# A change to a kernel

A Trainium2 kernel in raw Bass. Each change is traced through the code before it is run; then its result is given, and at the end why.

## The inputs

From the reference program:

~~~python
D_MODEL = 1024
BATCH = 1
SEQ = 128
DEPTH = 2
DEC_BATCH = 1
DEC_SEQ = 256
PAST_LEN = 128
GRID_W = 64
N_MIXERS = 2
N_LAYERS_A = (DEPTH + 1) // 2
N_LAYERS_B = DEPTH // 2
HD_A = 64
H_A = D_MODEL // (2 * HD_A)
H_B = 16
HD_B = D_MODEL // H_B
NA_KH = 8
NA_KW = 16
ROPE_BASE = 10000.0
N_GROUPS = 4
EXP_PER_GROUP = 8
N_EXPERTS = N_GROUPS * EXP_PER_GROUP
TOP_K = 2
D_EXPERT = 512
MOE_BLOCK = 128
Q_BLOCK = 128
LN_EPS = 1e-5
DEEPNORM_ALPHA = (2.0 * DEPTH) ** 0.25
DEEPNORM_BETA = (8.0 * DEPTH) ** -0.25
kernel_name = 'hybrid_diffattn_natten_hmoe_prefix_step'
_drawn_inputs = setup_inputs
def setup_inputs(seed: int = 0) -> dict:
    key = jax.random.key(seed)
    ks = jax.random.split(key, 26)
    f32 = jnp.float32
    D = D_MODEL
    def nrm(k, shape, scale):
        return jax.random.normal(k, shape, f32) * scale
    return {
        'x_prompt': nrm(ks[0], (BATCH, SEQ, D), 1.0),
        'x_sample': nrm(ks[1], (DEC_BATCH, DEC_SEQ, D), 1.0),
        'cache_a_k': nrm(ks[2], (DEC_BATCH, N_LAYERS_A, PAST_LEN, 2 * H_A, HD_A), 1.0),
        'cache_a_v': nrm(ks[3], (DEC_BATCH, N_LAYERS_A, PAST_LEN, H_A, 2 * HD_A), 1.0),
        'cache_b_k': nrm(ks[4], (DEC_BATCH, N_LAYERS_B, PAST_LEN, H_B, HD_B), 1.0),
        'cache_b_v': nrm(ks[5], (DEC_BATCH, N_LAYERS_B, PAST_LEN, H_B, HD_B), 1.0),
        'c': nrm(ks[6], (DEC_BATCH, D), 1.0),
        'c_ctx': nrm(ks[7], (D,), 1.0),
        'w_ada': nrm(ks[8], (DEPTH, D, 6 * D), 0.5 * D ** -0.5),
        'b_ada': nrm(ks[9], (DEPTH, 6 * D), 0.02),
        'ln_g': 1.0 + nrm(ks[10], (DEPTH, 2, D), 0.02),
        'ln_b': nrm(ks[11], (DEPTH, 2, D), 0.02),
        'w_qkv_a': nrm(ks[12], (N_LAYERS_A, D, 3 * D), D ** -0.5),
        'lam_a': nrm(ks[13], (N_LAYERS_A, 4, HD_A), 0.1),
        'subln_a': 1.0 + nrm(ks[14], (N_LAYERS_A, 2 * HD_A), 0.02),
        'w_o_a': nrm(ks[15], (N_LAYERS_A, D, D), DEEPNORM_BETA * D ** -0.5),
        'w_qkv_b': nrm(ks[16], (N_LAYERS_B, D, 3 * D), D ** -0.5),
        'rpb_b': nrm(ks[17], (N_LAYERS_B, H_B, 2 * NA_KH - 1, 2 * NA_KW - 1), 0.02),
        'w_o_b': nrm(ks[18], (N_LAYERS_B, D, D), DEEPNORM_BETA * D ** -0.5),
        'w_rg': nrm(ks[19], (DEPTH, D, N_GROUPS), D ** -0.5),
        'b_rg': nrm(ks[20], (DEPTH, N_GROUPS), 0.01),
        'w_re': nrm(ks[21], (DEPTH, D, N_EXPERTS), D ** -0.5),
        'b_re': nrm(ks[22], (DEPTH, N_EXPERTS), 0.01),
        'w_gate': nrm(ks[23], (DEPTH, N_EXPERTS, D, D_EXPERT), D ** -0.5),
        'w_up': nrm(ks[24], (DEPTH, N_EXPERTS, D, D_EXPERT), D ** -0.5),
        'w_down': nrm(ks[25], (DEPTH, N_EXPERTS, D_EXPERT, D), DEEPNORM_BETA * D_EXPERT ** -0.5),
    }
def setup_inputs(seed=0):
    import zlib
    import numpy as np
    out = dict(_drawn_inputs(seed))
    spreads = {}
    factors = {'cache_b_k': 6.238,
     'cache_b_v': 5.197,
     'lam_a': 8.0,
     'subln_a': 31.501,
     'rpb_b': 200.0,
     'b_rg': 54.463,
     'b_re': 64.0}
    for name, (base, spread) in spreads.items():
        noise = np.random.default_rng([zlib.crc32(name.encode()), seed]).standard_normal(out[name].shape)
        drawn = base * np.exp(spread * noise) if base else spread * noise
        out[name] = jnp.asarray(drawn.astype(out[name].dtype))
    for name, factor in factors.items():
        out[name] = (out[name] * factor).astype(out[name].dtype)
    return out
~~~

## The kernel

This version passes the check below. Parts that the changes do not touch are left out, as marked.

~~~python
from contextlib import ExitStack
import math
import numpy as np
import concourse.bass as bass
from concourse import mybir
P = 128
D = 1024
KD = D // P
NT = 3
LAYERS = 2
HEADS = 16
HD = 64
PAIRS = HEADS // 2
NE = 32
# ... lines 15 to 18 left out
BLK = 64
NB = (NT * P * TOPK + NE * (BLK - 1)) // BLK
NBX = NB + 2
RING = 6
GU, DN = 4, 2
POOL_CHUNKS = (3, 5)
CH = 2048
# ... lines 26 to 30 left out
ALPHA = (2.0 * LAYERS) ** 0.25
# ... lines 32 to 41 left out
C_ID, C_II, C_FLIP, C_TRI, C_ONE, C_IOTA, C_TOK, C_ROPE, C_WIN, C_ZERO, C_THR = np.cumsum(
    [0, P, BLK, P, P, P, P, NT, 2 * 2 * 32, GRID_W, P]).tolist()
C_N = C_THR + 8
# ... lines 45 to 47 left out
def constants():
# ... lines 49 to 54 left out
    c[:, C_ONE:C_ONE + P] = 1.0
# ... lines 56 to 70 left out
def backbone_kernel(nc, x_prompt, x_sample, cache_a_k, cache_a_v, cache_b_k, cache_b_v, c, c_ctx,
                    w_ada, b_ada, ln_g, ln_b, w_qkv_a, lam_a, subln_a, w_o_a, w_qkv_b, rpb_b, w_o_b,
# ... lines 73 to 75 left out
    with ctx:
        def sb(name, shape, dt=F32):
            return ctx.enter_context(nc.sbuf_tensor(name, shape, dt))
        def overlay(tensors):
            with ExitStack() as s:
                return [s.enter_context(nc.sbuf_tensor(n, shape, dt)) for n, shape, dt in tensors]
        def sem(name):
            return ctx.enter_context(nc.semaphore(name))
        def sem2(name):
            return [sem(f"{name}_{l}") for l in range(LAYERS)]
        cst = sb("cst", [P, C_N])
        x = sb("x", [P, NT, D])
        raw = sb("raw", [P, RING, CH])
        modb = sb("modb", [P, 4, D])
        wr = sb("wr", [P, LAYERS, KD, NG + NE])
        br = sb("br", [P, LAYERS, NG + NE])
        condr = sb("condr", [P, 2, KD])
        cond = sb("cond", [P, KD, 2])
        lamb = sb("lamb", [P, 4 * HD])
        lam = sb("lam", [P, 4])
        subg = sb("subg", [P, P])
        negm = sb("negm", [P, 2, 2])
        sums = sb("sums", [P, 2, 2])
        rsum = sb("rsum", [P, 2 * HEADS])
        st = sb("st", [P, 2, 6])
        mv = sb("mv", [P, NT, 2])
# ... lines 102 to 107 stand in the diff
        idy = sb("idy", [BLK, 1], I32)
# ... lines 109 to 121 stand in the diff
            ("gsb", [P, DE], F32), ("usb", [P, DE], F32), ("sg", [P, 4 * BLK], F32), ("hm", [P, 4 * BLK], F32),
            ("yl", [BLK, D], F32), ("yo", [BLK, D], F32)])
        sb("small_region", [P, 6144])
# ... lines 125 to 131 left out
        ypair = qkv[:, :, :].rearrange("p t n -> p (t n)").rearrange("p (s d) -> p s d", d=D)
        hank = o[:, :, :].rearrange("p t n -> p (t n)")
        ps_t = ctx.enter_context(nc.psum_tensor("ps", [P, 8 * 512], F32))
        ps = ps_t[:, :].rearrange("p (b n) -> p b n", b=8)
        def tile_ps(t):
            return ps_t[:, 1024 * t:1024 * (t + 1)]
        ident = cst[:, C_ID:C_ID + P]
        ident64 = cst[0:BLK, C_ID:C_ID + BLK]
        stack2 = cst[:, C_II:C_II + BLK]
        ones = cst[:, C_ONE:C_ONE + P]
        tri = cst[:, C_TRI:C_TRI + P]
        mdram = nc.dram_tensor("mdram", (LAYERS, 2, 6 * D), F32).ap()
        xmod = nc.dram_tensor("xmod", (NT * P, D), F32).ap()
        ybuf = nc.dram_tensor("ybuf", (TOPK * NT * P + BLK, D), F32).ap()
        bpad = nc.dram_tensor("bpad", (2, HEADS * BM, P), F32).ap()
        ld_small = sem("ld_small")
        ld_bada = sem("ld_bada")
        st_land = [sem(f"st_land{i}") for i in range(RING)]
# ... lines 150 to 156 stand in the diff
        hank_ld, flip_done, flip_used = sem("hank_ld"), sem("flip_done"), sem("flip_used")
        out_done = sem("out_done")
        ctx_ld = sem2("ctx_ld")
        h_rdy, hT_ps, hT_rdy = sem2("h_rdy"), sem2("hT_ps"), sem2("hT_rdy")
        qkv_done, qkv_ev = sem2("qkv_done"), sem2("qkv_ev")
        roped = sem("roped")
        qk_ps, qT_ev, kT_ev = sem2("qk_ps"), sem2("qT_ev"), sem2("kT_ev")
        sc_done, negm_rdy, exp_done, comb_done = sem2("sc_done"), sem2("negm_rdy"), sem2("exp_done"), sem2("comb_done")
        pT_done, pT_ev, pv_done, o_ev, o_rdy = sem2("pT_done"), sem2("pT_ev"), sem2("pv_done"), sem2("o_ev"), sem2("o_rdy")
        oT_ps, oT_rdy = sem2("oT_ps"), sem2("oT_rdy")
        xm_rdy, xmod_w, xT_ps, xT_rdy = sem2("xm_rdy"), sem2("xmod_w"), sem2("xT_ps"), sem2("xT_rdy")
        rt_pe, rt_dve, rt_act = sem2("rt_pe"), sem2("rt_dve"), sem2("rt_act")
        tab_rdy, tok_rdy = sem2("tab_rdy"), sem2("tok_rdy")
        moe_land = [[sem(f"moe_land{l}_{i}") for i in range(RING)] for l in range(LAYERS)]
        gu_high, gu_used, dn_high, dn_used = sem2("gu_high"), sem2("gu_used"), sem2("dn_high"), sem2("dn_used")
        gu_rest, up_rest, dn_rest, dn2_rest = sem2("gu_rest"), sem2("up_rest"), sem2("dn_rest"), sem2("dn2_rest")
        idx_rdy, idy_rdy, gath, xg_used = sem2("idx_rdy"), sem2("idy_rdy"), sem2("gath"), sem2("xg_used")
        xsh_rdy, xsl_rdy = sem2("xsh_rdy"), sem2("xsl_rdy")
        g_rdy, u_rdy, gut_done, sg_rdy, hm_rdy = sem2("g_rdy"), sem2("u_rdy"), sem2("gut_done"), sem2("sg_rdy"), sem2("hm_rdy")
# ... lines 176 to 188 stand in the diff
            return eng.value_load(tabi[0:1, bass.ds(col, 1)] if not isinstance(col, int) else tabi[0:1, col:col + 1],
                                  min_val=lo, max_val=hi)
        def wait_apart(eng, step, s, value):
# ... lines 192 to 201 left out
        def rests(eng, unit, l, b, ordn, chunks):
            for s in chunks:
# ... lines 204 to 206 left out
                unit.tensor_tensor(wl[:, s, :], raw[:, s, :], wh[:, s, :].bitcast(F32), ALU.subtract)\
                    .then_inc((gu_rest, gu_rest, gu_rest, up_rest, dn_rest, dn2_rest)[s][l], 1)
        block = ctx.enter_context(nc.Block())
        @block.sync
        def _(sp):
            def taken(l, s, i):
# ... lines 213 to 236 stand in the diff
                k = 0
                for cidx, nk in enumerate(WO_K):
                    n = WO0[l] + cidx
                    sp.wait_ge(st_free, n + 1)
# ... lines 241 to 253 stand in the diff
                        src = w[l, bass.ds(e, 1)]
                        kk = KD if s < GU else 4
                        part = kk // 2
                        src = src.rearrange("a (p k) n -> p (a k) n", k=kk)[:, part * (s % 2):part * (s % 2 + 1), :]
                        sp.dma_start(raw[:, s, :].rearrange("p (k n) -> p k n", k=part), src).then_inc(moe_land[l][s], 16)
                load(0, range(GU))
                with sp.Fori(1, n_act) as i:
                    load(i, range(2))
# ... lines 262 to 267 stand in the diff
                pool.dma_start(bpad[hf], consts[0:HEADS * BM, C_ZERO:C_ZERO + P]).then_inc(pad_zero, 16)
            pool.wait_ge(pad_zero, 32)
            for hf in range(2):
                pool.dma_start(bpad[hf].rearrange("(h m) n -> h m n", m=BM)[:, :, 48:48 + 2 * NA_KW - 1],
                               rpb_b[0, :, 5 - hf:5 - hf + BM, :]).then_inc(pad_done, 16)
            def rows(l, cnd, vec):
                return mdram[l, cnd:cnd + 1, vec * D:(vec + 1) * D].to_broadcast([P, D])
# ... lines 275 to 277 left out
                        pool.dma_start(modb[:, 2 * cnd + i, :], rows(l, cnd, vec)).then_inc(mod_ld, 16)
            def load_ln(l, stage):
                for cnd in range(2):
# ... lines 281 to 291 stand in the diff
                pool.dma_start(kctx[:, :], ck[0, 0].rearrange("t h d -> t (h d)")).then_inc(ctx_ld[l], 16)
                pool.dma_start(vctx[:, :], cv[0, 0].rearrange("t h d -> t (h d)")).then_inc(ctx_ld[l], 16)
                if l == 1:
                    for r in range(2):
                        if r:
                            pool.wait_ge(flip_done, 6)
                        for hf in range(2):
                            src = bass.AP(tensor=bpad.tensor, offset=(hf * HEADS * BM + r * 8 * BM) * P,
# ... lines 300 to 305 left out
                nk, nv = ((new_a_k, new_a_v), (new_b_k, new_b_v))[l]
                pool.wait_ge(qkv_ev[l], 6)
                pool.dma_start(nk[0, 0].rearrange("t h d -> t (h d)"), qkv[:, 0, D:2 * D]).then_inc(out_done, 16)
# ... lines 309 to 314 stand in the diff
                pool.wait_ge(xm_rdy[l], NT)
                pool.dma_start(xmod.rearrange("(t p) d -> p t d", p=P), qkv[:, :, 0:D]).then_inc(xmod_w[l], 16)
                pool.wait_ge(tok_rdy[l], 1)
# ... lines 318 to 321 left out
                def gather(b):
                    pool.tensor_copy(idx[:, :], toki[:, bass.ds(b, 1)] if not isinstance(b, int) else toki[:, b:b + 1])\
                        .then_inc(idx_rdy[l], 1)
                    wait_apart(pool, pool_steps, idx_rdy[l], b + 1)
                    pool.indirect_dma_start(out=xg[:, :], out_offset=None, in_=xmod,
                                            in_offset=bass.IndirectOffsetOnAxis(ap=idx[:, 0:1], axis=0))\
                        .then_inc(gath[l], 16)
                def store(b):
                    wait_apart(pool, pool_steps, yo_rdy[l], b + 2)
                    pool.tensor_copy(idy[:, :], rowi[:, bass.ds(b, 1)]).then_inc(idy_rdy[l], 1)
                    wait_apart(pool, pool_steps, idy_rdy[l], b + 1)
                    pool.indirect_dma_start(out=ybuf, out_offset=bass.IndirectOffsetOnAxis(ap=idy[:, 0:1], axis=0),
# ... lines 334 to 354 left out
                with pool.Fori(1, n_blk) as b:
# ... lines 356 to 361 left out
                wait_apart(pool, pool_steps, y_wr[l], n_blk * 16)
                load_ln(l, 1)
                pool.dma_start(ypair[:, 0:2 * NT, :], ybuf[0:2 * NT * P, :].rearrange("(s p) d -> p s d", p=P))\
# ... lines 365 to 370 stand in the diff
                pool.wait_ge(x_rdy[1], t + 1)
                dst = y_prompt[0] if t == 0 else y_sample[0, (t - 1) * P:t * P, :]
                pool.dma_start(dst, x[:, t, :]).then_inc(out_done, 16)
            pool.wait_ge(out_done, 16 * (4 + NT))
        @block.scalar
        def _(act):
# ... lines 377 to 380 left out
                small += 16
            load(condr[:, 0, :], c_ctx.rearrange("(p k) -> p k", k=KD))
            load(condr[:, 1, :], c[0].rearrange("(p k) -> p k", k=KD))
# ... lines 384 to 391 stand in the diff
                load(wr[:, l, :, 0:NG], w_rg[l].rearrange("(p k) n -> p k n", k=KD))
                load(wr[:, l, :, NG:], w_re[l].rearrange("(p k) n -> p k n", k=KD))
                load(br[:, l, 0:NG], b_rg[l:l + 1, :].to_broadcast([P, NG]))
                load(br[:, l, NG:], b_re[l:l + 1, :].to_broadcast([P, NE]))
            load(lamb[:, :], lam_a.rearrange("a f d -> a (f d)").to_broadcast([P, 4 * HD]))
            load(subg[:, :], subln_a.to_broadcast([P, P]))
            act.wait_ge(lam_rdy, 1)
            act.activation(lam[:, 2:4], lam[:, 0:2], ACT.Exp).then_inc(lam_rdy, 1)
            def take_transposed(dst, done, ready):
                for t in range(NT):
# ... lines 402 to 407 stand in the diff
                    for t in range(NT):
                        if t < NT - 1:
                            act.wait_ge(qkv_done[l], 2 * g + t + 1)
                        else:
                            act.wait_ge(st_free, RING + QKV0[l] + 4 * (g + 1))
                        act.activation(qkv[:, t, g * D:(g + 1) * D], tile_ps(t), ACT.Copy).then_inc(qkv_ev[l], 1)
                for j in range(PAIRS):
                    act.wait_ge(qk_ps[l], 2 * j + 1)
                    act.activation(qT[:, j, :], ps[:, 4 + 2 * (j % 2), 0:NT * P], ACT.Copy).then_inc(qT_ev[l], 1)
                def exps(u):
# ... lines 418 to 423 left out
                    for h in range(2):
                        src = ps[:, 2 * (u % 2) + h, 0:n] if l == 0 else s_sb[:, h, 0:n]
                        ins = act.activation(e[:, h, 0:n], src, ACT.Exp, bias=negm[:, u % 2, h:h + 1],
                                             scale=SCALE if l == 0 else 1.0, accum_out=sums[:, u % 2, h:h + 1])
                    ins.then_inc(exp_done[l], 1)
                def take_pT(u):
# ... lines 430 to 433 left out
                    if l == 0:
                        act.activation(probT[:, 0, 0:n], ps[:, 4 + u % 2, 0:n], ACT.Copy).then_inc(pT_ev[l], 1)
                    else:
                        act.activation(probT[:, :, 0:n], ps[:, 4:6, 0:n], ACT.Copy).then_inc(pT_ev[l], 1)
                def take_o(u):
                    if l == 0 and u % PAIRS == PAIRS - 1:
                        act.wait_ge(pv_done[l], u + 1)
                        act.activation(o[:, u // PAIRS, :], tile_ps(3), ACT.Copy).then_inc(o_ev[l], 1)
                exps(0)
                exps(1)
                for u in range(UNITS):
                    take_pT(u)
                    if u + 2 < UNITS:
# ... lines 447 to 453 stand in the diff
                act.wait_ge(tab_rdy[l], 1)
                n_blk = table(act, T_NBLK, 12, NB)
                def split_high(b, ordn, chunks):
                    for s in chunks:
# ... lines 458 to 460 left out
                        act.activation(wh[:, s, :], raw[:, s, :], ACT.Copy).then_inc(gu_high[l] if s < GU else dn_high[l], 1)
                def x_high(b):
                    act.wait_ge(xg_used[l], b + 1)
                    act.activation(xs[:, :, 0:BLK], ps[:, 0, :].rearrange("p (k n) -> p k n", k=KD), ACT.Copy)\
                        .then_inc(xsh_rdy[l], 1)
                def hidden(b):
# ... lines 467 to 471 left out
                    act.activation(hs[:, :, 0:BLK], hm[:, :].rearrange("p (k n) -> p k n", k=4), ACT.Copy)\
                        .then_inc(hh_rdy[l], 1)
                def body(b):
# ... lines 475 to 478 left out
                    act.activation(gsb[:, :], ps[:, 1, :], ACT.Copy).then_inc(g_rdy[l], 1)
# ... lines 480 to 493 left out
                    act.activation(usb[:, :], ps[:, 2, :], ACT.Copy).then_inc(u_rdy[l], 1)
# ... lines 495 to 501 left out
                    with act.If(first_next > 0):
                        split_high(b + 1, ord_next, range(2, GU))
# ... lines 504 to 530 stand in the diff
                    for k in range(KD):
                        ins = nc.tensor.transpose(tile_ps(t)[:, k * P:(k + 1) * P],
                                                  src(t).rearrange("p (c k) -> p k c", k=KD)[:, k, :], ident)
                    ins.then_inc(done, 1)
            def project(lhs, nk, k0, slot, last, tile_done):
                for kk in range(nk):
                    k = k0 + kk
                    for t in range(NT):
                        for hf in range(2):
                            ins = mm(ps[:, 2 * t + hf, :], lhs[:, k, t * P:(t + 1) * P],
                                     raw[:, slot, kk * D + hf * 512:kk * D + (hf + 1) * 512],
                                     start=(k == 0), stop=(k == KD - 1))
                        if tile_done is not None and last and kk == nk - 1 and t < NT - 1:
                            ins.then_inc(tile_done, 1)
                ins.then_inc(st_free, 1)
            for l in range(LAYERS):
                transpose_tiles(lambda t: qkv[:, t, 0:D], h_rdy[l], hT_ps[l])
                pe.wait_ge(hT_rdy[l], NT)
                for g in range(3):
                    if g:
                        pe.wait_ge(qkv_ev[l], 3 * g)
                    for ck in range(4):
                        n = QKV0[l] + 4 * g + ck
                        wait_chunk(pe, n)
                        project(hT, 2, 2 * ck, n % RING, ck == 3, qkv_done[l])
                    if l == 1 and g < 2:
                        pe.wait_ge(hank_ld, 32 * (g + 1))
                        for i in range(6):
# ... lines 559 to 561 left out
                            mm(ps[:, 6 + f % 2, :], cst[:, C_FLIP:C_FLIP + P], hank[:, i * 512:(i + 1) * 512],
# ... lines 563 to 569 left out
                for j in range(PAIRS):
# ... lines 571 to 574 left out
                    for t in range(NT):
                        ins = nc.tensor.transpose(ps[:, bq, t * P:(t + 1) * P], qkv[:, t, j * P:(j + 1) * P], ident)
                    ins.then_inc(qk_ps[l], 1)
                    kin = [qkv[:, 0, D + j * P:D + (j + 1) * P], kctx[:, j * P:(j + 1) * P],
                           qkv[:, 1, D + j * P:D + (j + 1) * P], qkv[:, 2, D + j * P:D + (j + 1) * P]]
                    for i in range(4):
                        ins = nc.tensor.transpose(ps[:, bk, i * P:(i + 1) * P], kin[i], ident)
                    ins.then_inc(qk_ps[l], 1)
                pe.wait_ge(qT_ev[l], PAIRS)
                pe.wait_ge(kT_ev[l], PAIRS)
                def values(t, i, lo, hi):
                    if t == 0:
                        return qkv[:, 0, 2 * D + lo:2 * D + hi]
                    return vctx[:, lo:hi] if i == 0 else qkv[:, i, 2 * D + lo:2 * D + hi]
                maps = 1 if l == 0 else 2
                def scores(u):
# ... lines 591 to 593 left out
                    for h in range(2):
                        ins = mm(ps[:, 2 * (u % 2) + h, 0:keys[t]],
                                 qT[HD * h:HD * (h + 1), j, t * P:(t + 1) * P],
                                 kT[HD * h:HD * (h + 1), j, key0[t]:key0[t] + keys[t]], start=True, stop=True)
                    ins.then_inc(sc_done[l], 1)
                def transpose_prob(u):
# ... lines 600 to 603 left out
                    for h in range(maps):
                        for i in range(nk):
                            ins = nc.tensor.transpose(ps[:, 4 + (u % 2 if l == 0 else h), i * P:(i + 1) * P],
                                                      prob[u % 2][:, h, i * P:(i + 1) * P], ident)
                    ins.then_inc(pT_done[l], 1)
                def attend(u):
# ... lines 610 to 615 left out
                    for h in range(maps):
                        lo = j * P + h * w
                        for i in range(nk):
                            ins = mm(tile_ps(3)[:, lo:lo + w], probT[:, h, i * P:(i + 1) * P], values(t, i, lo, lo + w),
                                     start=(i == 0), stop=(i == nk - 1))
                    ins.then_inc(pv_done[l], 1)
# ... lines 622 to 630 left out
                k = 0
                for cidx, nk in enumerate(WO_K):
                    n = WO0[l] + cidx
# ... lines 634 to 639 stand in the diff
                for t in range(NT):
                    for k in range(KD):
# ... lines 642 to 647 stand in the diff
                    for i in range(t + 1):
                        mm(ps[:, 7, t * NE:(t + 1) * NE], tri if i == t else ones, a_all[:, i, :],
                           start=(i == 0), stop=(i == t))
                for t in range(NT):
                    ins = mm(ps[0:NE, 5, 0:1], a_all[:, t, :], ones[:, 0:1], start=(t == 0), stop=(t == NT - 1))
                ins.then_inc(rt_pe[l], 1)
                pe.wait_ge(rt_dve[l], 3)
                mm(ps[0:NE, 4, 0:2], tri[0:NE, 0:NE], rt[0:NE, 600:602], start=True, stop=True)
                mm(ps[:, 3, 0:NE], rt[0:NE, 640:768], tri[0:NE, 0:NE], start=True, stop=True).then_inc(rt_pe[l], 1)
                pe.wait_ge(rt_dve[l], 4)
                mm(ps[0:1, 2, T_LIST:T_LIST + NE], cst[0:NE, C_TOK:C_TOK + 1], rt[0:NE, 800:832], start=True, stop=True)
                mm(ps[0:1, 2, T_ORD:T_ORD + 48], rt[0:NE, 605:606], rt[0:NE, 832:880], start=True, stop=True)
                mm(ps[0:1, 2, T_FIRST:T_FIRST + 48], rt[0:NE, 601:602], rt[0:NE, 880:928], start=True, stop=True)
                mm(ps[0:1, 2, T_NACT:T_NACT + 1], rt[0:NE, 601:602], ones[0:NE, 0:1], start=True, stop=True)
                mm(ps[0:1, 2, T_NBLK:T_NBLK + 1], rt[0:NE, 600:601], ones[0:NE, 0:1], start=True, stop=True)\
                    .then_inc(rt_pe[l], 1)
                pe.wait_ge(rt_dve[l], 5)
                for i in range(2 * NT):
                    ins = mm(ps[0:BLK, 1, 0:NBX], rt[:, 1200 + i * BLK:1200 + (i + 1) * BLK],
                             rt[:, 1600 + i * NBX:1600 + (i + 1) * NBX], start=(i == 0), stop=(i == 2 * NT - 1))
                ins.then_inc(rt_pe[l], 1)
# ... lines 669 to 671 left out
                def transpose_x(b):
                    wait_apart(pe, pe_steps, gath[l], (b + 1) * 16)
                    for k in range(KD):
                        ins = nc.tensor.transpose(ps[:, 0, k * BLK:(k + 1) * BLK],
                                                  xg[:, :].rearrange("p (c k) -> p k c", k=KD)[:, k, :], ident64)
                    ins.then_inc(xg_used[l], 1)
                def gate_or_up(b, ordn, i):
                    for s in range(2 * i, 2 * i + 2):
# ... lines 680 to 683 left out
                        for kk in range(4):
                            k = 4 * (s % 2) + kk
                            for part in (wh, wl):
                                ins = mm(ps[:, 1 + i, :], xs[:, k, :], part[:, s, kk * 512:(kk + 1) * 512],
                                         start=(k == 0 and part is wh), stop=(k == KD - 1 and part is wl))
                        ins.then_inc(gu_used[l], 1)
                def down(b, ordn):
# ... lines 691 to 693 left out
                    for s in range(GU, RING):
                        pe.wait_ge(*high(l, s, ordn))
                        pe.wait_ge(*rest(l, s, ordn))
                        for jj in range(2):
                            j = 2 * (s - GU) + jj
                            for hf in range(2):
                                for part in (wh, wl):
                                    ins = mm(ps[:, 5 + hf, :], hs[:, j, :],
                                             part[:, s, jj * D + hf * 512:jj * D + (hf + 1) * 512],
                                             start=(j == 0 and part is wh), stop=(j == 3 and part is wl))
                        ins.then_inc(dn_used[l], 1)
                def body(b):
# ... lines 706 to 713 left out
                    for i, (src, ready) in enumerate(((gsb, g_rdy), (usb, u_rdy))):
# ... lines 715 to 717 left out
                        for j in range(4):
                            ins = mm(ps[:, 3 + i, j * BLK:(j + 1) * BLK],
                                     src[:, :].rearrange("p (c j) -> p j c", j=4)[:, j, :], stack2, start=True, stop=True)
# ... lines 721 to 732 stand in the diff
            def chain(ins):
                dve.drain()
                return ins
            dve.sem_inc(ada_evac, 3)
            for l in range(LAYERS):
                dve.sem_inc(yo_rdy[l], 1)
# ... lines 739 to 754 stand in the diff
            v.tensor_reduce(lam[:, 0:2], lv[:, :, 0, :], AX, ALU.add).then_inc(lam_rdy, 1)
            chain(v.tensor_scalar(subg[:, :], subg[:, :], 1.0 - LAM_INIT, None, ALU.mult))
            dve.wait_ge(lam_rdy, 2)
            chain(v.tensor_tensor(lam[:, 0:1], lam[:, 2:3], lam[:, 3:4], ALU.subtract))
            chain(v.tensor_scalar(lam[:, 0:1], lam[:, 0:1], LAM_INIT, None, ALU.add))
            def modulate(l, stage, ready):
                dve.wait_ge(mod_ld, 64 * (2 * l + stage + 1))
                for t in range(NT):
                    sc = 0 if t == 0 else 2
                    chain(v.scalar_tensor_tensor(qkv[:, t, 0:D], modb[:, sc, :], 1.0, x[:, t, :], ALU.add, ALU.mult))
                    v.tensor_tensor(qkv[:, t, 0:D], qkv[:, t, 0:D], modb[:, sc + 1, :], ALU.add).then_inc(ready, 1)
                dve.drain()
                dve.sem_inc(mod_used, 1)
            def guess(r, a):
                ri = r.bitcast(I32)
                chain(v.tensor_single_scalar(ri, a.bitcast(I32), 1, op=ALU.arith_shift_right))
                chain(v.tensor_scalar(ri, ri, -1.0, float(0x5F3759DF), ALU.mult, ALU.add))
            def newton(r, a, tmp):
                chain(v.tensor_tensor(tmp, r, r, ALU.mult))
                chain(v.scalar_tensor_tensor(tmp, tmp, -0.5, a, ALU.mult, ALU.mult))
                chain(v.scalar_tensor_tensor(r, tmp, 1.5, r, ALU.add, ALU.mult))
# ... lines 776 to 779 left out
            def layer_norm(l, stage, src):
                dve.wait_ge(lnb_ld, 64 * (2 * l + stage + 1))
                for t in range(NT):
                    chain(v.tensor_tensor(t1[:, :], src(t), lnb[:, 0 if t == 0 else 1, :], ALU.mult))
                    chain(v.scalar_tensor_tensor(x[:, t, :], x[:, t, :], ALPHA, t1[:, :], ALU.mult, ALU.add))
# ... lines 785 to 788 left out
                chain(v.tensor_scalar(var[:, 0:NT], mv[:, :, 1], EPS, None, ALU.add))
                rsqrt(rstd[:, 0:NT], var[:, 0:NT], newt[:, 0:NT])
                for t in range(NT):
                    chain(v.tensor_scalar(x[:, t, :], x[:, t, :], mv[:, t, 0:1], rstd[:, t:t + 1], ALU.subtract, ALU.mult))
                    chain(v.tensor_tensor(x[:, t, :], x[:, t, :], lnb[:, 2, :], ALU.mult))
                    chain(v.tensor_tensor(x[:, t, :], x[:, t, :], lnb[:, 3, :], ALU.add))
                    if stage == 1:
# ... lines 796 to 803 stand in the diff
                        dve.wait_ge(qkv_ev[l], 3 * (g + 1))
                        for t in range(1, NT):
                            hv = qkv[:, t, g * D:(g + 1) * D].rearrange("p (h a b j) -> p h a b j", a=2, b=2, j=16)\
                                .rearrange("p h a b j -> p (h a) b j")
                            tb = C_ROPE + (t - 1) * 64
                            cosb = cst[:, tb:tb + 32].unsqueeze(1).to_broadcast([P, HEADS, 32])\
                                .rearrange("p h (a j) -> p h a j", a=2)
                            sinb = cst[:, tb + 32:tb + 64].unsqueeze(1).to_broadcast([P, HEADS, 32])\
# ... lines 812 to 816 left out
                            v.tensor_tensor(tmp[2], x2, cosb, ALU.mult)
                            chain(v.tensor_tensor(tmp[3], x1, sinb, ALU.mult))
                            v.tensor_tensor(x1, tmp[0], tmp[1], ALU.subtract)
                            v.tensor_tensor(x2, tmp[2], tmp[3], ALU.add).then_inc(roped, 1)
                            dve.drain()
                else:
                    for f in range(12):
                        dve.wait_ge(flip_done, f + 1)
                        v.tensor_tensor(btab[:, f * 512:(f + 1) * 512].rearrange("p (a n) -> p a n", n=GRID_W),
                                        ps[:, 6 + f % 2, :].rearrange("p (a n) -> p a n", n=GRID_W),
                                        cst[:, C_WIN:C_WIN + GRID_W].unsqueeze(1).to_broadcast([P, 8, GRID_W]),
                                        ALU.add).then_inc(flip_used, 1)
# ... lines 829 to 831 left out
                def maxima(u):
# ... lines 833 to 844 left out
                    if t:
# ... lines 846 to 848 left out
                        v.scalar_tensor_tensor(s_sb[:, :, P:n], sc[:, :, P:n], SCALE, bias, ALU.mult, ALU.add)
# ... lines 850 to 852 left out
                def combine(u):
# ... lines 854 to 857 left out
                    if l == 1:
                        at = (t % 2) * HEADS + 2 * j
                        v.reciprocal(rsum[:, at:at + 2], sums[:, u % 2, :])
# ... lines 861 to 868 left out
                def take_o(t):
                    dve.wait_ge(pv_done[l], PAIRS * (t + 1))
                    v.tensor_tensor(o[:, t, :].rearrange("p (h d) -> p h d", h=HEADS),
                                    tile_ps(3).rearrange("p (h d) -> p h d", h=HEADS),
                                    rsum[:, (t % 2) * HEADS:(t % 2 + 1) * HEADS].unsqueeze(2).to_broadcast([P, HEADS, HD]), ALU.mult)
# ... lines 874 to 876 left out
                def head_norm(t, step):
# ... lines 878 to 881 left out
                    elif step == 1:
                        chain(v.tensor_reduce(var[:, :], t1[:, :].rearrange("p (h d) -> p h d", d=P), AX, ALU.add))
                        chain(v.tensor_scalar(var[:, :], var[:, :], 1.0 / P, EPS, ALU.mult, ALU.add))
# ... lines 885 to 889 left out
                    elif step == 5:
                        chain(v.tensor_tensor(ov, ov, rstd[:, :].unsqueeze(2).to_broadcast([P, 8, P]), ALU.mult))
                    else:
                        v.tensor_tensor(ov, ov, subg[:, :].unsqueeze(1).to_broadcast([P, 8, P]), ALU.mult)\
# ... lines 894 to 912 left out
                dve.wait_ge(st_free, RING + WO0[l] + RING)
                layer_norm(l, 0, tile_ps)
                modulate(l, 1, xm_rdy[l])
                def col(a, n):
                    return rt[:, a:a + n]
                lg = col(128, NT * 36).rearrange("p (t n) -> p t n", t=NT)
                gl, el = lg[:, :, 0:NG], lg[:, :, NG:]
                rx = col(64, 15).rearrange("p (t n) -> p t n", t=NT)
                iota = cst[:, C_IOTA:C_IOTA + P]
                def b3(a, n):
                    return a.unsqueeze(2).to_broadcast([P, NT, n])
                def iota3(n):
                    return iota[:, 0:n].unsqueeze(1).to_broadcast([P, NT, n])
                def first_max(vals, n, mx, one):
                    tmp = col(288, NT * n).rearrange("p (t n) -> p t n", t=NT)
                    chain(v.tensor_reduce(mx, vals, AX, ALU.max))
                    chain(v.tensor_tensor(tmp, vals, b3(mx, n), ALU.is_equal))
                    chain(v.tensor_scalar(tmp, tmp, -1000.0, 1000.0, ALU.mult, ALU.add))
                    chain(v.tensor_tensor(tmp, tmp, iota3(n), ALU.add))
                    chain(v.tensor_reduce(col(20, NT), tmp, AX, ALU.min))
                    chain(v.tensor_tensor(one, iota3(n), b3(col(20, NT), n), ALU.is_equal))
                a_all = col(384, 96).rearrange("p (t e) -> p t e", t=NT)
                e1 = col(480, 96).rearrange("p (t e) -> p t e", t=NT)
                e2 = col(1024, 96).rearrange("p (t e) -> p t e", t=NT)
                dve.wait_ge(rt_pe[l], 1)
                chain(v.tensor_tensor(lg, ps[:, 6, 0:NT * 36].rearrange("p (t n) -> p t n", t=NT),
                                      br[:, l, :].unsqueeze(1).to_broadcast([P, NT, 36]), ALU.add))
                oneg = col(32, NT * NG).rearrange("p (t n) -> p t n", t=NT)
                first_max(gl, NG, col(0, NT), oneg)
                v.tensor_tensor(rx[:, :, 0:NG], gl, b3(col(0, NT), NG), ALU.subtract)
                pen = col(48, NT * NG).rearrange("p (t n) -> p t n", t=NT)
                chain(v.tensor_scalar(pen, oneg, BIG, -BIG, ALU.mult, ALU.add))
                e4 = el.rearrange("p t (g n) -> p t g n", g=NG)
                for t in range(NT):
                    chain(v.tensor_tensor(e4[:, t], e4[:, t], oneg[:, t, :].unsqueeze(2).to_broadcast([P, NG, EPG]), ALU.mult))
# ... lines 948 to 951 left out
                v.tensor_tensor(rx[:, :, NG], col(6, NT), col(3, NT), ALU.subtract).then_inc(rt_dve[l], 1)
                v.tensor_tensor(a_all, e1, e2, ALU.add).then_inc(rt_dve[l], 1)
# ... lines 954 to 1002 left out
                val, empty, half = (rt[0:BLK, 2048 + i * NBX:2048 + (i + 1) * NBX] for i in range(3))
# ... lines 1004 to 1026 left out
                def y_sum(b):
                    dve.wait_ge(*chunk_use(l, RING - 1, b + 1))
# ... lines 1029 to 1031 left out
                    v.tensor_tensor(yo[:, :], ps_t[0:BLK, 5 * 512:7 * 512], yl[:, :], ALU.add).then_inc(yo_rdy[l], 1)
# ... lines 1033 to 1097 left out
~~~

## The check

Each version is built for the chip and then run in the instruction-level simulator with its race detector on. The run must end, and the outputs must be finite and agree with the reference within bounds. A version can fail by a data race, a semaphore race, a deadlock, NaN or inf, wrong values, a read of memory that it has not written, or a refusal by the build. The simulator fills memory that was never written with NaN and refuses most reads of bytes that still belong to an earlier tile.

## Change 1, to the kernel above

~~~diff
--- before.py
+++ after.py
@@ -102,6 +102,7 @@
         var = sb("var", [P, 8])
         newt = sb("newt", [P, 8])
         rstd = sb("rstd", [P, 8])
+        mbias = sb("mbias", [1, 512])
         gatew = sb("gatew", [P, 2, NT])
         sloti = sb("sloti", [P, 2 * NT], I32)
         rowi = sb("rowi", [BLK, NBX], I32)
@@ -109,13 +110,14 @@
         toki = sb("toki", [BLK, NBX], I32)
         idx = sb("idx", [BLK, 1], I32)
         tabi = sb("tabi", [1, T_N], I32)
-        mrow, badb = overlay([("mrow", [2, LAYERS, 6 * D], F32), ("badb", [2, LAYERS, 6 * D], F32)])
+        mrow, badb = overlay([("mrow", [2, 6 * D], F32), ("badb", [2, 6 * D], F32)])
         qkv, hT, qT, kT, kctx, vctx, o = overlay([
             ("qkv", [P, NT, 3 * D], F32), ("hT", [P, KD, NT * P], F32), ("qT", [P, KD, NT * P], F32),
             ("kT", [P, KD, 4 * P], F32), ("kctx", [P, D], F32), ("vctx", [P, D], F32), ("o", [P, NT, D], F32)])
         wh, wl = overlay([("wh", [P, RING, CH], F32R), ("wl", [P, RING, CH], F32R)])
         sb("large_region", [P, 2 * RING * CH])
         rope, t1 = overlay([("rope", [P, 4, 512], F32), ("t1", [P, D], F32)])
+        (mst,) = overlay([("mst", [2, 3, 512], F32)])
         (btab,) = overlay([("btab", [P, HEADS * BM * GRID_W], F32)])
         xs, hs, xg, gsb, usb, sg, hm, yl, yo = overlay([
             ("xs", [P, KD, 2 * BLK], F32R), ("hs", [P, 4, 2 * BLK], F32R), ("xg", [BLK, D], F32),
@@ -150,7 +152,10 @@
         st_free = sem("st_free")
         cond_rdy = sem("cond_rdy")
         ada_evac = sem("ada_evac")
-        mrow_saved = sem2("mrow_saved")
+        mrow_saved = sem("mrow_saved")
+        mbias_ld = sem("mbias_ld")
+        mblk_saved = [sem(f"mblk_saved{i}") for i in range(3)]
+        mblk_ev = sem("mblk_ev")
         mod_ld, mod_used, lnb_ld = sem("mod_ld"), sem("mod_used"), sem("lnb_ld")
         lam_rdy = sem("lam_rdy")
         pad_zero, pad_done = sem("pad_zero"), sem("pad_done")
@@ -176,13 +181,18 @@
         hh_rdy, hl_rdy, yo_rdy, y_wr = sem2("hh_rdy"), sem2("hl_rdy"), sem2("yo_rdy"), sem2("y_wr")
         pool_steps, pe_steps = sem("pool_steps"), sem("pe_steps")
         yg_ld, x_rdy = sem2("yg_ld"), sem2("x_rdy")
-        ADA = 48
-        QKV0 = [ADA + 18 * l for l in range(LAYERS)]
+        ADA = 24
+        QKV0 = [ADA, 2 * ADA + 18]
         WO0 = [q + 12 for q in QKV0]
+        ADA1 = [WO0[0] + RING, WO0[0] + RING + ADA // 2]
+        MOE0 = [ADA1[1], WO0[1] + RING]
         w_qkv, w_o = [w_qkv_a, w_qkv_b], [w_o_a, w_o_b]
         keys = [P, 3 * P, 3 * P]
         key0 = [0, P, P]
         UNITS = NT * PAIRS
+        def ada_end(b):
+            return RING + ADA1[b // 6] + 2 * (b % 6) + 2
+        ADA_BANK = (6, 7, 6, 7, 0, 7) + (7, 4) * 3
         def wait_chunk(eng, n):
             eng.wait_ge(st_land[n % RING], 16 * (n // RING + 1))
         def table(eng, col, lo, hi):
@@ -213,24 +223,42 @@
                 if s < 3:
                     return gu_rest[l], i * 3 + (s + 1)
                 return (up_rest, dn_rest, dn2_rest)[s - 3][l], i + 1
-            with sp.Fori(0, LAYERS) as l:
-                with sp.Fori(0, 4) as m:
-                    for s in range(RING):
-                        col = m * 1536 + (s // 2) * 512
-                        sp.wait_ge(st_free, (l * 4 + m) * RING + s + 1)
+            with sp.Fori(0, 4) as m:
+                for s in range(RING):
+                    col = m * 1536 + (s // 2) * 512
+                    sp.wait_ge(st_free, m * RING + s + 1)
+                    sp.dma_start(
+                        raw[:, s, :].rearrange("p (k n) -> p k n", k=4),
+                        w_ada[0, :, bass.ds(col, 512)].rearrange("(p k) n -> p k n", k=KD)
+                        [:, 4 * (s % 2):4 * (s % 2) + 4, :]).then_inc(st_land[s], 16)
+            def load_bias(b):
+                if b:
+                    sp.wait_ge(st_free, ada_end(b - 1))
+                sp.dma_start(mbias[:, :], b_ada[1:2, b * 512:(b + 1) * 512]).then_inc(mbias_ld, 16)
+            def load_ada(half):
+                for i in range(6):
+                    b = 6 * half + i
+                    for c in range(2):
+                        n = ADA1[half] + 2 * i + c
+                        s = n % RING
+                        if half and i < 3:
+                            sp.wait_ge(*taken(0, s, n_act))
+                        else:
+                            sp.wait_ge(st_free, n + 1)
                         sp.dma_start(
                             raw[:, s, :].rearrange("p (k n) -> p k n", k=4),
-                            w_ada[bass.ds(l, 1), :, bass.ds(col, 512)].rearrange("a (p k) n -> p (a k) n", k=KD)
-                            [:, 4 * (s % 2):4 * (s % 2) + 4, :]).then_inc(st_land[s], 16)
+                            w_ada[1, :, b * 512:(b + 1) * 512].rearrange("(p k) n -> p k n", k=KD)
+                            [:, 4 * c:4 * c + 4, :]).then_inc(st_land[s], 16)
+                    if i >= 2:
+                        load_bias(b - 2)
+                load_bias(6 * half + 4)
+                load_bias(6 * half + 5)
             for l in range(LAYERS):
                 wq = w_qkv[l].rearrange("a (p k) n -> p (a k) n", k=KD)
                 for cidx in range(12):
                     n = QKV0[l] + cidx
                     g, ck = cidx // 4, cidx % 4
-                    if l and cidx < RING:
-                        sp.wait_ge(*taken(l - 1, cidx, n_act))
-                    else:
-                        sp.wait_ge(st_free, n + 1)
+                    sp.wait_ge(st_free, n + 1)
                     sp.dma_start(raw[:, n % RING, :].rearrange("p (k n) -> p k n", k=2),
                                  wq[:, 2 * ck:2 * ck + 2, g * D:(g + 1) * D]).then_inc(st_land[n % RING], 16)
                 wo = w_o[l].rearrange("a (p k) n -> p (a k) n", k=KD)
@@ -241,13 +269,15 @@
                     sp.dma_start(raw[:, n % RING, 0:nk * D].rearrange("p (k n) -> p k n", k=nk),
                                  wo[:, k:k + nk, :]).then_inc(st_land[n % RING], 16)
                     k += nk
+                if l == 0:
+                    load_ada(0)
                 sp.wait_ge(tab_rdy[l], 1)
                 n_act = table(sp, T_NACT, 2, NE)
                 def load(i, chunks):
                     e = table(sp, T_LIST + i, 0, NE - 1)
                     for s in chunks:
                         if s >= GU or isinstance(i, int):
-                            sp.wait_ge(st_free, WO0[l] + RING + s + 1)
+                            sp.wait_ge(st_free, MOE0[l] + s + 1)
                         if not isinstance(i, int):
                             sp.wait_ge(*taken(l, s, i))
                         w = (w_gate, w_up, w_down)[s // 2]
@@ -262,6 +292,8 @@
                     load(i - 1, range(GU, RING))
                     load(i, range(2, GU))
                 load(n_act - 1, range(GU, RING))
+                if l == 0:
+                    load_ada(1)
         @block.gpsimd
         def _(pool):
             for hf in range(2):
@@ -281,11 +313,9 @@
                     pool.dma_start(lnb[:, cnd, :], rows(l, cnd, 3 * stage + 2)).then_inc(lnb_ld, 16)
                 for i, w in enumerate((ln_g, ln_b)):
                     pool.dma_start(lnb[:, 2 + i, :], w[l, stage:stage + 1, :].to_broadcast([P, D])).then_inc(lnb_ld, 16)
-            for l in range(LAYERS):
-                pool.wait_ge(ada_evac, 3 + 12 * (l + 1))
-                pool.dma_start(mdram[l], mrow[:, l, :]).then_inc(mrow_saved[l], 16)
-            for l in range(LAYERS):
-                pool.wait_ge(mrow_saved[l], 16)
+            pool.wait_ge(ada_evac, 3 + 12)
+            pool.dma_start(mdram[0], mrow[:, :]).then_inc(mrow_saved, 16)
+            pool.wait_ge(mrow_saved, 16)
             load_mod(0, 0)
             for l in range(LAYERS):
                 ck, cv = ((cache_a_k, cache_a_v), (cache_b_k, cache_b_v))[l]
@@ -309,6 +339,9 @@
                 pool.wait_ge(qkv_ev[l], 9)
                 pool.dma_start(nv[0, 0].rearrange("t h d -> t (h d)"), qkv[:, 0, 2 * D:3 * D]).then_inc(out_done, 16)
                 pool.wait_ge(mod_used, 2 * l + 1)
+                if l == 1:
+                    for i in range(3):
+                        pool.wait_ge(mblk_saved[i], 64)
                 load_mod(l, 1)
                 pool.wait_ge(pv_done[l], UNITS)
                 load_ln(l, 0)
@@ -365,6 +398,8 @@
                     .then_inc(yg_ld[l], 16)
                 if l == 0:
                     pool.wait_ge(mod_used, 2)
+                    for i in range(3):
+                        pool.wait_ge(mblk_saved[i], 32)
                     load_mod(1, 0)
                     pool.wait_ge(x_rdy[0], NT)
             for t in range(NT):
@@ -384,8 +419,7 @@
             load(cst[:, :], consts)
             act.wait_ge(ld_small, small)
             act.activation(cond[:, :, :].rearrange("p k c -> p c k"), condr[:, :, :], ACT.Silu).then_inc(cond_rdy, 1)
-            for l in range(LAYERS):
-                act.dma_start(badb[:, l, :], b_ada[l:l + 1, :].to_broadcast([2, 6 * D])).then_inc(ld_bada, 16)
+            act.dma_start(badb[:, :], b_ada[0:1, :].to_broadcast([2, 6 * D])).then_inc(ld_bada, 16)
             load(x[:, 0, :], x_prompt[0])
             load(x[:, 1:3, :], x_sample[0].rearrange("(t p) d -> p t d", p=P))
             for l in range(LAYERS):
@@ -402,6 +436,13 @@
                     act.wait_ge(done, t + 1)
                     act.activation(dst[:, :, t * P:(t + 1) * P], tile_ps(t).rearrange("p (k n) -> p k n", k=KD),
                                    ACT.Copy).then_inc(ready, 1)
+            def take_ada(b):
+                act.wait_ge(st_free, ada_end(b))
+                if b >= 3:
+                    act.wait_ge(mblk_saved[b % 3], 16 * (b // 3))
+                act.activation(mst[:, b % 3, :], ps[0:2, ADA_BANK[b], :], ACT.Copy).then_inc(mblk_ev, 1)
+                act.wait_ge(mblk_ev, b + 1)
+                act.dma_start(mdram[1, :, b * 512:(b + 1) * 512], mst[:, b % 3, :]).then_inc(mblk_saved[b % 3], 16)
             for l in range(LAYERS):
                 take_transposed(hT, hT_ps[l], hT_rdy[l])
                 for g in range(3):
@@ -447,7 +488,12 @@
                         exps(u + 2)
                     take_o(u)
                 take_transposed(oT, oT_ps[l], oT_rdy[l])
+                if l == 0:
+                    for b in range(4):
+                        take_ada(b)
                 take_transposed(hT, xT_ps[l], xT_rdy[l])
+                if l == 0:
+                    take_ada(4)
                 rx = rt[:, 64:64 + 15]
                 act.wait_ge(rt_dve[l], 1)
                 act.activation(rx, rx, ACT.Exp).then_inc(rt_act[l], 1)
@@ -504,27 +550,47 @@
                 act.wait_ge(xmod_w[l], 16)
                 act.wait_ge(rt_dve[l], 1)
                 split_high(0, 0, range(GU))
+                if l == 0:
+                    take_ada(5)
+                    for i in range(3):
+                        act.wait_ge(mblk_saved[i], 32)
                 x_high(0)
                 body(0)
                 with act.Fori(1, n_blk) as b:
                     body(b)
+                if l == 0:
+                    for b in range(6, 12):
+                        take_ada(b)
         @block.tensor
         def _(pe):
             mm = nc.tensor.matmul
             pe.sem_inc(st_free, RING)
             pe.wait_ge(cond_rdy, 1)
-            with pe.Fori(0, LAYERS) as l:
-                with pe.Fori(0, 4) as m:
-                    it = l * 4 + m
-                    for s in range(RING):
-                        pe.wait_ge(st_land[s], (it + 1) * 16)
-                        if s % 2 == 0:
-                            pe.wait_ge(ada_evac, it * 3 + s // 2 + 1)
-                        for kk in range(4):
-                            k = 4 * (s % 2) + kk
-                            ins = mm(ps[0:2, s // 2, :], cond[:, k, :], raw[:, s, kk * 512:(kk + 1) * 512],
-                                     start=(k == 0), stop=(k == KD - 1))
+            with pe.Fori(0, 4) as m:
+                for s in range(RING):
+                    pe.wait_ge(st_land[s], (m + 1) * 16)
+                    if s % 2 == 0:
+                        pe.wait_ge(ada_evac, m * 3 + s // 2 + 1)
+                    for kk in range(4):
+                        k = 4 * (s % 2) + kk
+                        ins = mm(ps[0:2, s // 2, :], cond[:, k, :], raw[:, s, kk * 512:(kk + 1) * 512],
+                                 start=(k == 0), stop=(k == KD - 1))
+                    ins.then_inc(st_free, 1)
+            def ada_block(b):
+                out = ps[0:2, ADA_BANK[b], :]
+                if b >= 2:
+                    pe.wait_ge(mblk_ev, b - 1)
+                for c in range(2):
+                    n = ADA1[b // 6] + 2 * (b % 6) + c
+                    wait_chunk(pe, n)
+                    for kk in range(4):
+                        k = 4 * c + kk
+                        ins = mm(out, cond[:, k, :], raw[:, n % RING, kk * 512:(kk + 1) * 512],
+                                 start=(k == 0), stop=False)
+                    if c == 0:
                         ins.then_inc(st_free, 1)
+                pe.wait_ge(mbias_ld, 16 * (b + 1))
+                mm(out, cst[0:1, C_ONE:C_ONE + 2], mbias[:, :], start=False, stop=True).then_inc(st_free, 1)
             def transpose_tiles(src, ready, done):
                 for t in range(NT):
                     pe.wait_ge(ready, t + 1)
@@ -634,6 +700,10 @@
                     wait_chunk(pe, n)
                     project(oT, nk, k, n % RING, False, None)
                     k += nk
+                if l == 0:
+                    for b in range(4):
+                        ada_block(b)
+                    pe.wait_ge(mblk_ev, 4)
                 transpose_tiles(lambda t: qkv[:, t, 0:D], xm_rdy[l], xT_ps[l])
                 pe.wait_ge(xT_rdy[l], NT)
                 w36 = NG + NE
@@ -642,6 +712,8 @@
                         ins = mm(ps[:, 6, t * w36:(t + 1) * w36], hT[:, k, t * P:(t + 1) * P], wr[:, l, k, :],
                                  start=(k == 0), stop=(k == KD - 1))
                 ins.then_inc(rt_pe[l], 1)
+                if l == 0:
+                    ada_block(4)
                 pe.wait_ge(rt_dve[l], 2)
                 a_all = rt[:, 384:480].rearrange("p (t e) -> p t e", t=NT)
                 for t in range(NT):
@@ -721,12 +793,19 @@
                         ins.then_inc(gut_done[l], 1)
                         if i == 0:
                             transpose_x(b + 1)
+                if l == 0:
+                    ada_block(5)
+                    pe.wait_ge(mblk_ev, 5)
                 transpose_x(0)
                 body(0)
                 with pe.Fori(1, n_blk) as b:
                     body(b)
                 last_blk = table(pe, T_LAST, 11, NB - 1)
                 down(last_blk, table(pe, T_ORD + last_blk, 0, NE - 1))
+                if l == 0:
+                    for b in range(6, 12):
+                        ada_block(b)
+                    pe.wait_ge(mblk_ev, 12)
         @block.vector
         def _(dve):
             v = nc.vector
@@ -739,16 +818,12 @@
                 dve.sem_inc(gu_rest[l], 3)
                 for s in (up_rest, dn_rest, dn2_rest):
                     dve.sem_inc(s[l], 1)
-            dve.wait_ge(ld_bada, 16 * LAYERS)
-            with dve.Fori(0, LAYERS) as l:
-                with dve.Fori(0, 4) as m:
-                    it = l * 4 + m
-                    for i in range(3):
-                        dve.wait_ge(st_free, it * RING + RING + 2 * i + 2)
-                        at = bass.ds(m * 1536 + i * 512, 512)
-                        v.tensor_tensor(mrow[:, bass.ds(l, 1), at].rearrange("p a n -> p (a n)"), ps[0:2, i, :],
-                                        badb[:, bass.ds(l, 1), at].rearrange("p a n -> p (a n)"),
-                                        ALU.add).then_inc(ada_evac, 1)
+            dve.wait_ge(ld_bada, 16)
+            with dve.Fori(0, 4) as m:
+                for i in range(3):
+                    dve.wait_ge(st_free, m * RING + RING + 2 * i + 2)
+                    at = bass.ds(m * 1536 + i * 512, 512)
+                    v.tensor_tensor(mrow[:, at], ps[0:2, i, :], badb[:, at], ALU.add).then_inc(ada_evac, 1)
             dve.wait_ge(ld_small, 16 * (3 + 2 + 4 * LAYERS + 2))
             lv = lamb[:, :].rearrange("p (a b d) -> p a b d", a=2, b=2)
             chain(v.tensor_tensor(lv[:, :, 0, :], lv[:, :, 0, :], lv[:, :, 1, :], ALU.mult))
@@ -796,8 +871,7 @@
                         dve.sem_inc(x_rdy[l], 1)
             for l in range(LAYERS):
                 if l == 0:
-                    for i in range(LAYERS):
-                        dve.wait_ge(mrow_saved[i], 16)
+                    dve.wait_ge(mrow_saved, 16)
                 modulate(l, 0, h_rdy[l])
                 if l == 0:
                     for g in range(2):
~~~

### Trace

1. Hunks in order.
- SBUF: adds `mbias` [1,512]. Shrinks `mrow`/`badb` to layer 0. Adds `mst` [2,3,512] as an overlay at the base of `small_region`.
- Semaphores: `mrow_saved` becomes single; `mbias_ld`, `mblk_saved[3]` and `mblk_ev` are new.
- Numbering: `ADA`=24, `QKV0`=[24,66], `WO0`=[36,78], `ADA1`=[42,54], `MOE0`=[54,84]; `ADA_BANK` is new.
- SP: one ada loop, `load_bias`, `load_ada(0)` before the tables, `load_ada(1)` after the experts. The qkv `taken` wait is removed.
- Pool: mdram[0] store only; waits of 32 before `load_mod(1,0)` and 64 before `load_mod(1,1)`.
- ACT: `take_ada` for 0-3, 4, 5, 6-11. PE: `ada_block` at matching places. DVE: a single ada loop.

2. Chunk numbering. All bases are multiples of 6, so slots restart at 0. Landings per slot before chunk 54 are 4 (ada) + 2 (qkv) + 1 (wo) + 2 (first half) = 9, and `wait_chunk(54)` wants 16*10. Chunk 66 has 11 before it and wants 16*12. Counts match.

3. Slot reuse on `st_free`. It starts at 6 and reads 6+c after c chunks. Chunk 42 waits 43, so chunk 36 is consumed. Expert load slot s waits 54+s+1, which means chunk 48+s is consumed. Layer 1 waits 84+s+1, chunk 78+s. Chunk 66 waits 67, chunk 60 consumed, so the dropped `taken` is replaced. `load_ada(1)` for i<3 uses `taken(0, s, n_act)`; for s=0 that is `gu_rest` ≥ 3*n_act+1. The seed of 3 plus 3 per expert reaches this exactly at the last expert's slot 0. Good.

4. Does bias ordering deadlock? First half: chunk 49 waits 50, block 0 finished, whose bias was issued at i=2. Chunk 51 waits 52, block 1, bias 1 issued at i=3. Chunk 53 waits 54, block 2, bias 2 issued at i=4. `load_bias(5)` waits `ada_end(4)`=58. PE reaches block 4 after the logits, with no SP work beyond bias 4 needed. Second half: chunk 61 waits 62, block 6; `load_bias(6)` was issued at i=2 with block 8. The last, `load_bias(11)`, waits `ada_end(10)`=70; block 10 uses chunks 62,63, both landed. No cycle.

5. Is `mbias` overwritten early? `load_bias(b)` waits `ada_end(b-1)`, incremented by the bias matmul itself. One load is in flight at a time, so `mbias_ld` ≥ 16*(b+1) is unambiguous.

6. PSUM. Blocks 0-3 use 6,7,6,7; b=2 waits `mblk_ev`≥1, b=3 waits ≥2. DVE's layer norm reads banks 0-5 meanwhile. Logits enter bank 6 after `pe.wait_ge(mblk_ev, 4)`. Block 4 uses bank 0 after `xT_rdy`; `transpose_x(0)` follows `mblk_ev`≥5. Block 5 uses bank 7 after the routing handshakes. Block 6 reuses bank 7 but waits only ≥5. Is block 5 evacuated? ACT runs `take_ada(5)` before `x_high(0)`, whose output feeds body(0)'s matmuls, so PE is already behind it. Block 7 uses bank 4, whose `gut` result feeds the hidden values that the last `down` consumes.

7. New matmul: `cst[0:1, C_ONE:C_ONE+2]` is [1,2] ones and `mbias` is [1,512], K=1, one bank, fp32, at partitions 0-1. The group opens at k=0 and closes on the bias. Operands are legal.

8. Space. Visible allocations plus about 0.5 KB for `tabi`: about 87,500 + `mbias` 2,048 + 98,304 + 24,576 = about 212,430 bytes, against about 208 KiB. Lines 125-131 and `T_N` are not printed, so the sum is close but cannot be formed exactly. No refusal can be claimed.

9. What shares bytes with `mst`? It takes bytes 0-6143 of the small region. `xs` (4096) plus `hs` (2048) are the same bytes; `rope` 0-8191; `t1` starts at 8192; `btab` covers from 0, written in 2048-byte pieces by f. At take_ada(0) `rope` is long done, since attention consumed its results. Before `x_high(0)`, ACT waits `mblk_saved[i]`≥32 for all three: blocks 0-5 have left `mst`. That guard closes the first half.

10. Second half, entering `mst`. take_ada(6) waits `st_free`≥62, which PE raises after `down(last_blk)`, so PE's `hs` and `xs` reads are over. A trailing low-half write of `xs` by DVE for the extra gathered block could matter; its lines are left out, so nothing rests on it.

11. Second half, leaving `mst`. take_ada(9), (10), (11) wait `mblk_saved` ≥48, which proves blocks 6, 7, 8 stored. Their own stores raise the counts to 64. Who waits for 64? Only Pool: `if l == 1: ... pool.wait_ge(mblk_saved[i], 64)`, ahead of `load_mod(1, 1)`. Pool's earlier wait before `load_mod(1,0)` is 32. Of blocks 9 to 11, PE's `pe.wait_ge(mblk_ev, 12)` shows only that the ACT copies finished.

12. Next writer of those bytes: layer 1, DVE, `v.tensor_tensor(btab[:, f * 512:(f + 1) * 512]...)` after `dve.wait_ge(flip_done, f + 1)`. f=0,1,2 write bytes 0-2047, 2048-4095, 4096-6143 on all partitions, exactly `mst` slots 0,1,2, from which the DMAs of blocks 9,10,11 read.

13. Does a chain through Pool order them? `flip_done` 1-3 come from PE after `pe.wait_ge(hank_ld, 32)`. Pool issues the first `hank` loads before `qkv_ev` 6, 9 and the 64 wait, so that wait lies after f=0..2's inputs. ACT's `qkv_ev` and `hT_rdy` follow the issue of the stores only. The Trainium skill's DMA page says the completion semaphore at its full count is what shows a transfer has finished; issue on ACT's queue is no substitute. Unprinted lines are unchanged and cannot name `mblk_saved`, a new semaphore. The write is unordered against three DMA reads.

14. DRAM side. `load_mod(1,0)` reads vectors 0 and 1, blocks 0-3, covered by 32. `load_ln(1,0)` takes vector 2, blocks 4-5, covered too. Stage 1 waits 64. Each `mblk_saved` has one store in flight, so its thresholds are unambiguous.

15. Weighing: numbering, PSUM, bias and DRAM handshakes hold. The fault is the missing completion order between the stores of blocks 9-11 and the `btab` writes f=0..2. By timing the stores would usually finish first, so values may well be right, but the race detector is expected to report a data race. Residual doubts are the near-full SBUF and how strictly the detector treats issued DMA reads.

Verdict before the run: it fails with a data race (chance of passing: 16 in 100).

### Result

The version failed with a data race.

~~~text
RaceCondition: Single-core race (core 0)
WRITE(btab) without proper synchronization with prior op READ(mst) that updates mblk_saved0 to 64, but this WRITE only waited on mblk_saved0 >= 48. The prior op is SDMA packets on HWDGE queue of Activation (qActDynamicHW) engines 0,1 (#25 on engine 0).
Prior Instruction I-1652 : ACT DMACopy wait:S[mblk_ev]>=10 out=[dt.float32@mdram_set+16896:[[6144, 2], [1, 512]]] in=[dt.float32@mst_set:[[1536, 2], [1, 512]]] queue=qActDynamicHW mode=Copy oob_is_err=True cce_op=AluOpType.bypass single_packet=False ant_dge_precooked=True  update:S[mblk_saved0]+=16
Current Instruction I-5602 : DVE TensorTensor wait:S[flip_done]>=1 out=[dt.float32@btab_set:[[6144, 128], [1, 512]]] in=[dt.float32@ps_set+3072:[[4096, 128], [1, 512]], dt.float32@cst_set+835:[[1035, 128], [0, 8], [1, 64]]] op=AluOpType.add  update:S[flip_used]++1
~~~

## Trying a fix

Steps 11 to 13 already found this fault: block 9's store reads `mst` slot 0 and raises `mblk_saved0` to 64, while the `btab` write after `flip_done` >= 1 knows only 48. The repair is to give DVE all three counts of 64, since blocks 10 and 11 face f=1 and f=2 alike.

~~~diff
--- before.py
+++ after.py
@@ -895,4 +895,6 @@
                             dve.drain()
                 else:
+                    for i in range(3):
+                        dve.wait_ge(mblk_saved[i], 64)
                     for f in range(12):
                         dve.wait_ge(flip_done, f + 1)
~~~

Four stores per slot give exactly 64, so DVE passes only after the last reads of `mst` have completed, ahead of every `btab` write. ACT issues these stores before its layer 1 work, and their copies need only layer 0 chunks and biases, so no cycle arises. No space or numbering changes. The remaining risk is a later fault in layer 1 that the stopped run hid; the printed handshakes there appear sound. Chance of passing: 88 in 100.

The patched version passed the check.

The run confirms that DVE's three waits for 64 satisfy the race detector and that no later fault was hidden; the patched version was not run on a chip. The patch cures the fault and keeps the whole change. It orders `btab` pieces f=0 to 2 behind the last stores, and f=0 now waits for all three slots although it needs only slot 0.

## Why change 1 failed

The deciding rule is on the Trainium skill's DMA page: the full completion count is what shows an engine that a DMA has finished, its reads included, and the mere issue of the DMA does not show it. Before the change no DMA read this region for the modulation rows: they were stored from `mrow`, and DVE waited for both `mrow_saved` semaphores at 16 before `modulate(0, 0, ...)`. A chip has no other guard here. A late store would send `btab` data into `mdram`, so harm is possible, though the time between makes it unlikely (not run).

The trace in hindsight. Steps 11, 12 and 13 hold and decided it.

Recounted: `ada_end(6)` is 62 and `ada_end(10)` is 70. Slots have 9 landings before chunk 54 and 11 before chunk 66. The message's `mdram` offset 16896 equals 12288 + 9*512, which is block 9.

Step 8 could not form the space sum exactly because lines that set constants, `T_N` among them, are left out; the run shows that the build accepts it. Step 10 left open a trailing write of `xs` because its lines are left out, and step 14's vectors 0 and 1 also rest on partly unprinted lines. The patched version keeps both places unchanged and passes, so the checker finds no fault there.

To carry over. When a new DMA staging buffer is overlaid on existing buffers, take the last store from each slot and check that the next writer of those bytes, under any name and on any engine, is ordered after its full completion count. If that writer is itself a DMA, its write also comes after the store's read where its packet follows the store's packet in the same ring, that is one queue of one DMA engine; nothing is ordered across engines. A wait for that count on another queue helps only if the writer depends on something issued after it.
